# A change to a kernel

A Trainium2 kernel in raw Bass. Each change is traced through the code before it is run; then its result is given, and at the end why.

## The inputs

From the reference program:

~~~python
D_MODEL = 1024
BATCH = 1
SEQ = 512
DEPTH = 1
CTX_LEN = 256
GRID_W = 64
HEAD_DIM = 128
N_HEADS_GDN = 4
N_HEADS_RET = 4
W_GDN = N_HEADS_GDN * HEAD_DIM
W_RET = N_HEADS_RET * HEAD_DIM
MIX_WIDTH = W_GDN + W_RET
IN_COLS = 4 * W_GDN + 4 * N_HEADS_GDN + 4 * W_RET
CONV_K = 5
CHUNK = 64
D_FF = ((8 * D_MODEL + 3 * 256 - 1) // (3 * 256)) * 256
ROPE_THETA = 10000.0
ROPE_SEQ_PAIRS = 16
ROPE_ROW_PAIRS = 24
ROPE_COL_PAIRS = 24
HALF = HEAD_DIM // 2
NORM_EPS = 1e-6
DEPTH_2 = 2
D_CONV = D_MODEL
CONV_GROUPS = 8
SHORT_CONV_K = 3
D_RNN = D_MODEL
RNN_HEADS = 4
RNN_HEAD_DIM = D_RNN // RNN_HEADS
RNN_CONV_K = 4
LRU_C = 8.0
N_BRANCH = 2
D_FF_2 = 2816
D_IN = 3 * D_CONV + 2 * D_RNN + N_BRANCH * D_MODEL
SPLITS = (D_CONV, 2 * D_CONV, 3 * D_CONV, 3 * D_CONV + D_RNN, 3 * D_CONV + 2 * D_RNN)
ALPHA = (2.0 * DEPTH_2) ** 0.25
BETA = (8.0 * DEPTH_2) ** -0.25
LN_EPS = 1e-5
_drawn_inputs = setup_inputs
def setup_inputs(seed=0):
    out = dict(first_inputs(seed))
    for name, value in second_inputs(seed + 1).items():
        if name != "x":
            out[name + "_2"] = value
    return out
def setup_inputs(seed=0):
    import zlib
    import numpy as np
    out = dict(_drawn_inputs(seed))
    spreads = {}
    factors = {'gdn_norm_g': 3.252,
     'ret_norm_g': 2.932,
     'b_merge_2': 4.31,
     'rc_b_2': 3.503,
     'rg_b_2': 6.706}
    for name, (base, spread) in spreads.items():
        noise = np.random.default_rng([zlib.crc32(name.encode()), seed]).standard_normal(out[name].shape)
        drawn = base * np.exp(spread * noise) if base else spread * noise
        out[name] = jnp.asarray(drawn.astype(out[name].dtype))
    for name, factor in factors.items():
        out[name] = (out[name] * factor).astype(out[name].dtype)
    return out
~~~

## The kernel

This version passes the check below. Parts that the changes do not touch are left out, as marked.

~~~python
from contextlib import ExitStack, contextmanager
import numpy as np
import concourse.bass as bass
from concourse import mybir
F32 = mybir.dt.float32
F32R = mybir.dt.float32r
U8 = mybir.dt.uint8
ALU = mybir.AluOpType
ACT = mybir.ActivationFunctionType
P = 128
D = 1024
KT = D // P
# ... lines 13 to 27 left out
SLOTS, RAW = 4, 4
# ... lines 29 to 55 left out
FAST_FROM, FAST_UNITS = 4, 18
FAST_CHUNKS = 2 * FAST_UNITS
PRODUCTS = 7
N_DONE = N_LAYER + 2 * FAST_UNITS * (PRODUCTS - 2)
N_HIGH = N_DONE + 2 * 3
FFN_AT = [N_HEAD + KT] + [N_B1 + l * N_LAYER + n for l in range(LAYERS) for n in (0, N_LAYER - 3 * FT)]
FAST_AT = [n + 2 * FAST_FROM for n in FFN_AT]
HIGH_AT = [n + f * (FAST_UNITS * (PRODUCTS - 2) + 3) for f, n in enumerate(FAST_AT)]
COPY_AT = [f * (FAST_UNITS + 1) + f // 2 * KT for f in range(len(FAST_AT))]
assert FAST_FROM % 2 == 0 and FAST_FROM + FAST_UNITS == FT and RAW == SLOTS
# ... lines 66 to 76 left out
HALF = LAT // 2
HALVES = (slice(0, HALF), slice(HALF, LAT))
class Norm:
    def __init__(self, order, last, moments, rows, second=None):
        self.order, self.last, self.lead = order, last, KT - last
# ... lines 82 to 100 left out
    def up(self, n=1):
        self.k += n
        return self.base + self.k
# ... lines 104 to 107 left out
def rounds(engine, count, *pers):
# ... lines 109 to 115 left out
    for (t, n), (base, k) in zip(pers, starts):
# ... lines 117 to 126 left out
def build(nc, x_in, stream, ada, params, consts, masks, rope, out):
    ctx = ExitStack()
    with ctx:
        base = 1152
        KB = 1024
        def at(name, off, shape, dt=F32):
# ... lines 133 to 173 left out
        fourth_sum = at("fourth_sum", 104 * KB, [P, KT // 2, HALF])
        form_one = at("form_one", 120 * KB, [P, KT // 2, 2, HALF], F32R)
        form_three = at("form_three", 128 * KB, [P, KT // 2, 2, HALF], F32R)
# ... lines 177 to 192 left out
        form_two = at("form_two", to + 8 * KB, [P, KT // 2, 2, HALF], F32R)
# ... lines 194 to 211 left out
        gts = [[[g[0], negative[0], *g[2:6], q, *g[7:]] for g, q in zip(gt, first_queries)], gt]
# ... lines 213 to 238 left out
        s_part = sem("part")
# ... lines 240 to 246 left out
        s_cs = sem("cs")
# ... lines 248 to 250 left out
        s_done = sem("done")
# ... lines 252 to 272 left out
        s_hi = sem("hi")
# ... lines 274 to 320 left out
        s_silu = sem("silu")
# ... lines 322 to 352 left out
        s_sums = sem("sums")
# ... lines 354 to 381 left out
        sum_one, sum_two, sum_four = four(ps[4]), four(ps[5]), four(ps[6])
        form_four = acts[:, 0:KT // 2, :, HALVES[1]]
        pieces = [slice(0, KT // 4), slice(KT // 4, KT // 2)]
        in_banks = lambda b: [ps[b + i][:, :].rearrange("p (k n) -> p k n", k=KT // 4) for i in range(2)]
# ... lines 386 to 449 left out
        def _(pool):
            hi = Tally()
            def low_part(slot):
                pool.wait_ge(s_hi, hi.up())
# ... lines 454 to 495 left out
            sums, flo = Tally(), Tally()
# ... lines 497 to 503 left out
            def low_of(at, i, src):
                slot, tiles = half_slot(at, i)
                pool.wait_ge(s_hi, hi.now + i + 1)
                return nc.gpsimd.tensor_tensor(w_lo[:, slot, tiles, :], src, f32(w_hi[:, slot, tiles, :]), ALU.subtract)
            def operands(at, j, entry=None):
# ... lines 509 to 513 left out
                low_of(at, 0, raw[:, up, low_half, :]).then_inc(s_flo, 1)
                low_of(at, 2, third_sum[:, :, :]).then_inc(s_flo, 1)
                low_of(at, 4, raw[:, up, high_half, :]).then_inc(s_flo, 1)
                if entry is not None:
                    pool.wait_ge(s_cs, COPY_AT[entry] + 1)
                    for part in pieces:
                        nc.gpsimd.tensor_tensor(form_four[:, part, 1, :], fourth_sum[:, part, :],
                                                f32(form_four[:, part, 0, :]), ALU.subtract)
                pool.wait_ge(s_sums, sums.up(3))
                low_of(at, 5, raw[:, gate, high_half, :]).then_inc(s_lo, 2)
                hi.up(PRODUCTS)
            n = N_PROJ + SLOTS
            for ffn, at in enumerate(FAST_AT):
                low_parts(n, at)
                hi.up(3)
                sums.up(4)
# ... lines 530 to 532 left out
                with rounds(pool, FAST_UNITS // 2 - 1, (hi, 2 * PRODUCTS), (sums, 6), (flo, 6),
# ... lines 534 to 542 left out
        def _(pe):
# ... lines 544 to 546 left out
            def chunk(outs):
                s = slot[0] % SLOTS
                slot[0] += 1
                pe.wait_ge(s_hi, n_hi.up())
# ... lines 551 to 558 left out
                last.then_inc(s_done, 1)
# ... lines 560 to 609 left out
            def first_items():
                slots = [(slot[0] + i) % SLOTS for i in range(2)]
                slot[0] += 2
                for k in range(TILES):
                    pe.wait_ge(s_h1, k + 1)
                    for i, s in enumerate(slots):
                        if k == 0:
                            pe.wait_ge(s_hi, n_hi.up())
# ... lines 618 to 623 left out
                    for i, s in enumerate(slots):
# ... lines 625 to 630 left out
                        if k == KT - 1:
                            last.then_inc(s_done, 1)
# ... lines 633 to 694 left out
            for q in range(H):
                sl = slot[0] % SLOTS
                slot[0] += 1
                pe.wait_ge(s_hi, n_hi.up())
                pe.wait_ge(s_lo, n_lo.up())
                for n, t in enumerate((2, 3, 0, 1, 4, 5) if q == 0 else range(NC)):
# ... lines 701 to 710 left out
                    if t == NC - 1:
                        last.then_inc(s_done, 1)
# ... lines 713 to 769 left out
            def key_products(s, d, half):
                c = order[d][s]
                if half == 0:
# ... lines 773 to 775 left out
                for h in HEADS[half]:
                    keys = kT[:, h, c * P:(c + 1) * P]
                    last = mm(ps[4 * d + 3][:, h * P:(h + 1) * P], keys, keys, start=True, stop=True)
                if half == 1:
                    last.then_inc(s_kk, 1)
            def keys_queries(s, d, half):
                c = order[d][s]
                if half == 0:
                    pe.wait_ge(s_gS[d], s)
                for h in HEADS[half]:
                    last = mm(ps[4 * d + 3][:, h * P:(h + 1) * P], kT[:, h, c * P:(c + 1) * P],
                              qT[:, h, c * P - CTX:(c + 1) * P - CTX], start=True, stop=True)
                if half == 1:
                    last.then_inc(s_qk, 1)
            def keys_state(s, d, half):
                c = order[d][s]
                if half == 0:
# ... lines 793 to 797 left out
                for h in HEADS[half]:
                    last = mm(ps[4 * d + 2][:, h * P:(h + 1) * P], kT[:, h, c * P:(c + 1) * P],
                              gts[s % 2][d][11][:, h, :], start=True, stop=True)
                if half == 1:
# ... lines 802 to 846 left out
            for s in range(NCC, NC):
# ... lines 848 to 860 left out
                if s == NCC + 2:
                    for d in range(2):
                        for half in range(2):
                            key_products(0, d, half)
# ... lines 865 to 875 left out
            for s in range(NC):
                both = [(d, order[d][s], 4 * d, gts[s % 2][d]) for d in range(2)]
                for lev in range(1, 7):
                    NA = both[0][3][1]
                    for g in range(2):
# ... lines 881 to 884 left out
                        for j, h in enumerate(HEADS[g]):
# ... lines 886 to 888 left out
                            else:
                                for d in range(2):
                                    half = slice(d * P // 2, (d + 1) * P // 2)
                                    last = mm(ps[b][:, j * P + d * P // 2:j * P + (d + 1) * P // 2], NA[:, h, :],
                                              both[d][3][2][:, h, half], start=True, stop=True)
# ... lines 894 to 958 left out
            def whole_then_halves(norm, row, mean=True):
# ... lines 960 to 962 left out
                def product(h, i, between=None):
                    s, bank = slots[i], ps[norm.bank(norm.lead + i, h)][:, HALVES[h]]
                    if h == 0:
                        pe.wait_ge(s_hi, n_hi.up())
# ... lines 967 to 982 left out
            def opening(banks, high, low, n, first=0, second=None):
                slots = [(slot[0] + j) % SLOTS for j in range(SLOTS)]
                slot[0] += SLOTS
                part = lambda w, x: (lambda j, k: mm(
                    ps[banks[j]][:, :], w[:, slots[j], k, :], pair(first + k)[x],
# ... lines 988 to 990 left out
                for k in range(KT - 2):
                    pe.wait_ge(high, n.up())
                    for j in range(SLOTS - (k == 0)):
                        if k == 0:
                            pe.wait_ge(s_hi, n_hi.up())
                            if second and banks[j] in (2, 6):
                                pe.wait_ge(s_go[banks[j] // 4], 4)
# ... lines 998 to 1004 left out
                    if k == 0:
                        pe.wait_ge(s_hi, n_hi.up())
                        if second:
                            pe.wait_ge(s_go[banks[SLOTS - 1] // 4], 4)
# ... lines 1009 to 1017 left out
                for j in range(SLOTS):
# ... lines 1019 to 1026 left out
                    last.then_inc(s_done, 1)
# ... lines 1028 to 1048 left out
            def in_halves(norm, product, mean=True):
# ... lines 1050 to 1055 left out
                for i in range(norm.last):
                    pe.wait_ge(s_pre, before + (i + 1 if norm.second is None else 0))
                    product(1, i, None if i else first_sums).then_inc(s_done, 1)
            def opening_in_halves(norm, mean=True):
# ... lines 1060 to 1065 left out
                for h in range(2):
                    for k in range(KT):
                        pe.wait_ge(s_xhi, n_x.up())
                        for j in range(2):
                            if h == 0 and k == 0:
                                if j:
                                    pe.wait_ge(s_pre, n_pre.now + (norm.last - 1))
                                pe.wait_ge(s_hi, n_hi.up())
# ... lines 1074 to 1079 left out
                        for j in range(2):
                            last = part(j, k, h, w_hi, 1)
                            if h and k == KT - 1:
                                last.then_inc(s_done, 1)
                        if h == 0 and k == 3:
                            second_sums(norm, mean)
                    for j in range(2, SLOTS):
                        if h == 0:
                            pe.wait_ge(s_hi, n_hi.up())
# ... lines 1089 to 1093 left out
                        if h:
                            last.then_inc(s_done, 1)
# ... lines 1096 to 1101 left out
            def fast_unit(at, j):
                low = lambda k, x: acts[:, k, x, HALVES[0]]
                form = lambda f: (lambda k, x: f[:, k, x, :])
                moving = (low, form(form_two), form(form_three), form(form_one), lambda k, x: low(TILES // 2 + k, x), form(form_four),
# ... lines 1106 to 1110 left out
                for i in range(PRODUCTS):
                    s, tiles = half_slot(at, i)
                    x, out = moving[i], outs[i]
                    pe.wait_ge(s_hi, n_hi.up())
# ... lines 1115 to 1134 left out
                    last.then_inc(s_done, 1)
                n_comb.up(5)
            def ffn(norm, fast_at, mean=True):
                pe.wait_ge(s_prod, n_prod.up(2))
                opening_in_halves(norm, mean)
                for _ in range(FAST_FROM // 2 - 1):
# ... lines 1141 to 1143 left out
                with rounds(pe, FAST_UNITS // 2, (n_hi, 2 * PRODUCTS), (n_lo, 4), (n_prod, 2), (n_flo, 6),
# ... lines 1145 to 1149 left out
                def down_four(k, a):
# ... lines 1151 to 1156 left out
                    pe.wait_ge(s_hi, n_hi.up())
# ... lines 1158 to 1168 left out
                    last.then_inc(s_done, 1)
# ... lines 1170 to 1175 left out
                def down_one(q, n=TILES):
                    s = slot[0] % SLOTS
                    tiles = [(DOWN[4 + f // FT], f % FT) for f in range(TILES * q, TILES * q + n)]
                    pe.wait_ge(s_hi, n_hi.up())
# ... lines 1180 to 1190 left out
                    if n == TILES:
                        slot[0] += 1
                        last.then_inc(s_done, 1)
# ... lines 1194 to 1199 left out
                def product(h, _, between=None):
                    out = ps[AFTER_DOWN.bank(KT - 1, h)][:, HALVES[h]]
                    for k in range(FT):
                        s, i = slots[(k + 2) // TILES], (k + 2) % TILES
                        if h == 0 and i == 0:
                            pe.wait_ge(s_hi, n_hi.up())
# ... lines 1206 to 1210 left out
                        if h and i == TILES - 1 and k < FT - 1:
                            last.then_inc(s_done, 1)
# ... lines 1213 to 1220 left out
            n_mix = {q: Tally() for q in ("xc", "yb", "merge", "half", "gate", "row", "mg")}
            n_mix["ya"], n_mix["mlo"] = Tally(1), Tally(1 + 2 * H)
            fast = [(n_flo, 6 * FAST_UNITS), (n_slo, 6 * FAST_UNITS + 6), (n_comb, 10 * FAST_UNITS)]
            tallies = [*fast, (n_hi, N_HIGH), (n_lo, N_LAYER), (n_pre, UNITS), (n_q, ADDS), (n_s, ADDS), (n_sq, UNITS), (n_x, 48), (n_prod, 44),
                       (n_hid, 44), (n_mix["ya"], KT), (n_mix["xc"], KT), (n_mix["yb"], KT),
                       (n_mix["merge"], 2 * KT), (n_mix["mg"], 2 * KT), (n_mix["half"], KT), (n_mix["gate"], KT), (n_mix["row"], KT), (n_mix["mlo"], KT)]
            for l in layers(*tallies):
# ... lines 1228 to 1236 left out
                def head_gates(h):
                    if h:
                        pe.wait_ge(s_hg, n_mix["half"].up(2))
# ... lines 1240 to 1280 left out
                n_mix["half"].up(2)
# ... lines 1282 to 1296 left out
        def _(act):
# ... lines 1298 to 1303 left out
            loaded, used = [Tally() for _ in range(RAW)], Tally()
            def hi_part():
# ... lines 1306 to 1308 left out
                A(w_hi[:, s, :, :], raw[:, s % RAW, :, :], ACT.Copy).then_inc(s_hi, 1)
            def done():
                act.wait_ge(s_done, used.up())
                hi_part()
            chunks = lambda n: ((used, n), *((t, 16 * n // RAW) for t in loaded))
# ... lines 1314 to 1329 left out
            for k in range(KT):
# ... lines 1331 to 1335 left out
                if k % 2 == 0 and q < 4:
# ... lines 1337 to 1339 left out
                    for part in range(2):
                        last = A(slices[:, q % 2, part, :], ps[(6, 4)[q % 2] + part][:, 0:2 * P], ACT.Copy)
# ... lines 1342 to 1345 left out
            for i in range(n + 2):
                if i < n:
                    kind, h = items[i]
                    L, C = ps[2 * (i % 2)], ps[2 * (i % 2) + 1]
                    act.wait_ge(s_done, used.up())
# ... lines 1351 to 1358 left out
                    if kind in CONV:
                        off, o2 = (2, CTX + 6) if kind != "q" else (2, 2)
                        if i == 0 or (kind == "q" and h == 0):
                            z = epsc[:, 2:4]
                            A(b[:, 0:2], z, ACT.Copy)
                            if kind != "q":
                                A(b[:, CTX + 2:CTX + 4], z, ACT.Copy)
                                A(b[:, CTX + 4:CTX + 6], z, ACT.Copy)
                                A(b[:, TOK + 6:TOK + 8], z, ACT.Copy)
                            else:
                                A(b[:, LAT + 2:LAT + 4], z, ACT.Copy)
                        if kind != "q":
                            A(b[:, 2:CTX + 2], C[:, 0:CTX], ACT.Copy)
                        A(b[:, o2:o2 + LAT], L[:, :], ACT.Copy).then_inc(s_pread, 1)
                    elif kind in ROPED:
                        c, half = cbuf(i), (slice(0, P // 2), slice(P // 2, P))
                        parts = [(slice(0, CTX), C[:, 0:CTX]), (slice(CTX, TOK), L)] if kind == "rk" else [(slice(0, LAT), L)]
                        for cols, bank in parts:
                            A(b[:, cols], bank[:, :], ACT.Copy)
                            for a in range(2):
                                last = A(c[half[a], cols], bank[half[1 - a], :], ACT.Copy)
                        last.then_inc(s_pread, 1)
                    elif kind == "ab":
                        A(b[0:16, 0:CTX], C[0:16, 0:CTX], ACT.Copy)
                        A(b[0:16, CTX:TOK], L[0:16, :], ACT.Copy).then_inc(s_pread, 1)
# ... lines 1384 to 1443 left out
            def scaled_keys(s):
                for d in range(2):
# ... lines 1446 to 1451 left out
                    for h in range(H):
                        last = A(zbuf(d, s)[:, h, :], rktok[:, c, h, :], ACT.Copy, scale=zeta[:, 4 * d + h:4 * d + h + 1])
                    last.then_inc(s_rkz[d], 1)
            def first_outputs(s, d):
                c = order[d][s]
                act.wait_ge(s_rod[d], s - NCC + 1)
                A(oret[:, :, c * P - CTX:(c + 1) * P - CTX],
                  ps[4 * d + 1][:, :].rearrange("p (h n) -> p h n", h=H), ACT.Copy).then_inc(s_ro[d], 1)
            for _ in range(H - 1):
                done()
            for t in range(NC):
                if t < NC - 1:
                    act.wait_ge(s_rvt, t + 1)
                else:
                    act.wait_ge(s_done, used.up())
                A(rvtok[:, t, :], ps[t][:, :], ACT.Copy).then_inc(s_rv, 1)
# ... lines 1468 to 1493 left out
            def decayed_keys(s, d):
# ... lines 1495 to 1497 left out
                for h in range(H):
                    col = 24 * d + 4 * c + h
                    last = A(t[9][:, h, :], ktok[:, c, h, :], ACT.Copy, scale=tok[:, 5, col:col + 1])
# ... lines 1501 to 1521 left out
            def head_operand(j):
                act.wait_ge(s_yf, j + 1)
                A(acts[:, j, 0, :], (oret if j < H else ogdn)[:, j % H, :], ACT.Copy).then_inc(s_mh, 1)
            for s in range(NC):
                both = [(d, order[d][s], 4 * d, gts[s % 2][d]) for d in range(2)]
                for lev in range(1, 7):
                    for g in range(2):
                        act.wait_ge(s_gy[g], 6 * s + lev)
                        A(both[g][3][4][:, 0:2, :].rearrange("p h n -> p (h n)"), ps[4 * g][:, 0:2 * P],
                          ACT.Copy).then_inc(s_gyc[g], 1)
                        if lev == 6:
                            act.wait_ge(s_gt[g], s + 1)
                            for d in range(2):
                                last = A(both[d][3][3][:, 2 * g:2 * g + 2, :].rearrange("p h n -> p (h n)"),
                                         ps[4 * g + 2][:, 2 * d * P:2 * (d + 1) * P], ACT.Copy)
# ... lines 1537 to 1557 left out
                for d, c, b, t in both:
                    act.wait_ge(s_vp[d], s + 1)
                    for h in range(H):
                        col = 24 * d + 4 * c + h
                        last = A(t[10][:, h, :], ps[b + 3][:, h * P:(h + 1) * P], ACT.Copy,
# ... lines 1563 to 1580 left out
            def norm(n, b=None, mean=True, keep=False, ahead=(1,) * 5, result=False):
# ... lines 1582 to 1598 left out
                def tile(h, k):
                    row = ps[n.rows[h][k % 2]][:, 0:HALF]
                    shift = dict(bias=b(k)) if b else {}
                    kind = ACT.Identity if b else ACT.Copy
# ... lines 1603 to 1608 left out
                        done()
                    square(i, slice(0, LAT), i - 1 if i > 1 else 0)
                for j in range(n.last):
                    half_square(0, j)
                root(0)
                done()
                if n.last == 1:
                    for k in range(4):
                        tile(0, k)
                    half_square(1, 0)
                    done()
                    for k in range(4, KT):
                        tile(0, k)
                    done()
                else:
                    half_square(1, 0)
                    tile(0, 0)
                    tile(0, 1)
                    done()
                    half_square(1, 1)
                    for k in range(2, 5):
                        tile(0, k)
                    half_square(1, 2)
                    done()
                    for k in range(5, KT):
                        tile(0, k)
                root(1)
                for k in range(KT):
                    tile(1, k)
                qadd.up(n.adds)
            comb, sums, thirds = Tally(2), Tally(), Tally()
            def silu(j):
                A(tmp[0][:, :], ps[2 * j][:, :], ACT.Silu).then_inc(s_silu, 1)
            def hidden_high(unit):
                act.wait_ge(s_prod, 2 + prod.up())
                A(acts[:, bass.ds(unit + 8, 1), 0, :], tmp[1][:, :], ACT.Copy).then_inc(s_hh, 1)
            def plain_pair(unit):
                for j in range(2):
                    done()
                    silu(j)
                    done()
                    hidden_high(unit + j)
            def operand(at, j, i):
                gate, up = (at + 2 * j) % RAW, (at + 2 * j + 1) % RAW
                src = (raw[:, up, low_half, :], sum_two, third_sum[:, :, :], sum_one, raw[:, up, high_half, :],
                       raw[:, gate, high_half, :], sum_four)[i]
                if i == 0:
                    act.wait_ge(s_raw[up], loaded[up].up(16))
                elif i == 1:
                    act.wait_ge(s_sums, sums.up(3))
                elif i == 2:
                    act.wait_ge(s_third_sum, thirds.up())
                elif i == 5:
                    act.wait_ge(s_raw[gate], loaded[gate].up(16))
                s, tiles = half_slot(at, i)
                A(w_hi[:, s, tiles, :], src, ACT.Copy).then_inc(s_hi, 1)
            def fast_unit(unit, j, formed):
                act.wait_ge(s_done, used.now + 2)
                A(first_copy, ps[2 * j][:, HALVES[0]], ACT.Copy).then_inc(s_cs, 1)
                for i in range(4):
                    act.wait_ge(s_done, used.up())
                    formed(i)
                act.wait_ge(s_comb, comb.now + 3)
                A(tmp[0][:, HALVES[1]], tmp[0][:, HALVES[1]], ACT.Silu).then_inc(s_silu, 1)
                for i in (4, 5):
                    act.wait_ge(s_done, used.up())
                    formed(i)
                act.wait_ge(s_comb, comb.now + 4)
                A(tmp[0][:, HALVES[0]], tmp[0][:, HALVES[0]], ACT.Silu).then_inc(s_silu, 1)
                act.wait_ge(s_done, used.up())
# ... lines 1679 to 1703 stand in the diff
                        fast_unit(i * 2 + (FAST_FROM + j), j, lambda n: operand(at, 1 - j, n))
                fast_unit(FAST_FROM + FAST_UNITS - 2, 0, lambda n: operand(at, 1, n))
                slot[0] += FAST_CHUNKS
                fast_unit(FAST_FROM + FAST_UNITS - 1, 1, lambda n: hi_part() if n in (1, 3, 5, 6) else None)
            def ffn(fast_at):
                fast_units(fast_at)
                with rounds(act, 2, *chunks(SLOTS)):
                    for _ in range(SLOTS):
                        done()
                for _ in range(2 * SLOTS, FT // 2):
                    done()
            norm(AFTER_FIRST, lambda k: mod[:, 3 * KT + k, 0:1], mean=False, keep=True)
            ffn(FAST_AT[0])
            norm(AFTER_DOWN, mean=False, ahead=CHUNKS_AHEAD)
            yaf, xcf, sig, ath, m2, hg, yb, merge = (Tally() for _ in range(8))
            fast = [(comb, 10 * FAST_UNITS), (sums, 6 * FAST_UNITS + 8), (thirds, 2 * FAST_UNITS)]
            tallies = [*fast, (used, N_DONE), *((t, 16 * N_LAYER // RAW) for t in loaded), (pre, UNITS), (qadd, ADDS), (nrow, 48), (var, 6), (prod, 44),
                       (yaf, KT), (xcf, KT), (sig, H), (ath, KT), (m2, H), (hg, KT), (yb, KT), (merge, 2 * KT)]
            for l in layers(*tallies):
                lay = prm[:, C_LAY + l * L_W:C_LAY + (l + 1) * L_W]
                shift = lambda j: (lambda k: lay[:, L_LNB + KT * j + k:L_LNB + KT * j + k + 1])
                ffn(FAST_AT[2 * l + 1])
                norm(AFTER_DOWN, shift(0), ahead=CHUNKS_AHEAD)
                for f in range(KT):
                    b = 3 * (f % 2)
                    done()
                    A(mt[0][:, 0:LAT], ps[b][:, :], ACT.Copy).then_inc(s_cs, 1)
                    done()
                    done()
                    act.wait_ge(s_yaf, yaf.up())
                    A(acts[:, 8 + f, 0, :], mt[3][:, 0:LAT], ACT.Copy).then_inc(s_yah, 1)
                def split_row(h, j):
                    act.wait_ge(s_xcf, xcf.up())
                    A(acts[:, xcp(h, j), 0, :], xcb(h, j), ACT.Copy).then_inc(s_xch, 1)
                def split_h(h):
                    for j in range(2):
                        act.wait_ge(s_hg, hg.up())
                        A(acts[:, 16 + 2 * h + j, 0, :], geb(h, j), ACT.Copy).then_inc(s_ybh, 1)
                def roots():
                    act.wait_ge(s_m2, m2.up())
                    for j in range(2):
                        A(ps[4 + j][:, :], ps[4 + j][:, :], ACT.Sqrt).then_inc(s_root, 1)
                def gelus(h):
                    for j in range(2):
                        act.wait_ge(s_done, used.up())
                        if j == 0:
                            hi_part()
                        if h and j == 0:
                            roots()
                        if h > 1 and j == 0:
                            act.wait_ge(s_yb, yb.up(2))
                        A(geb(h, j), ps[2 + j][:, :], ACT.Gelu_apprx_tanh).then_inc(s_gelu, 1)
                    hi_part()
                def head_gates(h):
                    done()
                    for j in range(2):
                        f = 2 * h + j
                        A(ps[4 + j][:, :], ps[4 + j][:, :], ACT.Sigmoid, bias=lay[:, L_RGB + f:L_RGB + f + 1])
                        last = A(mt[8 + j][:, 0:LAT], ps[6 + j][:, :], ACT.Sigmoid,
                                 bias=lay[:, L_RGB + KT + f:L_RGB + KT + f + 1])
                    last.then_inc(s_sig, 1)
                    act.wait_ge(s_sig, sig.up())
                    for j in range(2):
                        f = 2 * h + j
                        A(mt[10 + j][:, 0:LAT], mt[8 + j][:, 0:LAT], ACT.Exp, scale=lay[:, L_C8 + f:L_C8 + f + 1])
                        last = A(ps[6 + j][:, :], mt[8 + j][:, 0:LAT], ACT.Tanh, scale=lay[:, L_N8 + f:L_N8 + f + 1])
                    last.then_inc(s_ath, 1)
                    act.wait_ge(s_ath, ath.up())
                    for j in range(2):
                        last = A(mt[12 + j][:, 0:LAT], mt[10 + j][:, 0:LAT], ACT.Square)
# ... lines 1774 to 1804 left out
                for m in range(KT):
                    done()
                    act.wait_ge(s_merge, merge.now + merged(m))
                    A(acts[:, 24 + m, 0, :], tmp[2 + m % 2][:, :], ACT.Copy).then_inc(s_mh, 1)
# ... lines 1809 to 1817 left out
        def _(dve):
# ... lines 1819 to 2208 left out
            done, silu, hh, out_t, prod, pre, sadd, xhi, xw, xlo = (Tally() for _ in range(10))
            hid, stat, std, sqx, qadd = Tally(1), Tally(1), Tally(1), Tally(KT), Tally(KT // 2)
            def norm(n, residual, ready, mean=True, rows=True, g=None, b=None, result=False):
# ... lines 2212 to 2225 left out
                def add_square(i, unit, tokens):
                    dve.wait_ge(s_sqx, square + (unit + 1))
# ... lines 2228 to 2243 left out
                    if rows and i < KT - 1:
                        add_row(i, HALVES[0])
                    add_square(i - 1, i - 1, HALVES[0] if i > n.lead else slice(0, LAT))
                def second_unit(j):
                    i = n.lead + j
                    dve.wait_ge(s_done, done.up(FT // 2 if n.last == 1 else 1))
                    plus_residual(i, 1, HALVES[1])
                    if rows and i < KT - 1:
                        add_row(i, HALVES[1])
                def second_square(j):
                    add_square(n.lead + j, n.lead + n.last + j, HALVES[1])
                def half(h, between):
                    tokens, stats, moments = HALVES[h], ps[STAT[h]], ps[n.moments[h]]
                    negative, factor = moments[:, 0:HALF], moments[:, HALF:LAT]
                    row = lambda k: ps[n.rows[h][k % 2]][:, 0:HALF]
                    centred = [None] * KT
                    def centre(k):
                        TT(X[:, k, tokens], X[:, k, tokens], negative, ALU.add).then_inc(s_dve, 1)
                        centred[k] = step.up()
                    def low(k):
                        dve.wait_ge(s_xw, xw.up())
                        low_part, high = acts[:, k, 1, tokens], f32(acts[:, k, 0, tokens])
                        (STT(low_part, row(k), b(k), high, ALU.add, ALU.subtract) if b else
                         TT(low_part, row(k), high, ALU.subtract)).then_inc(s_xlo, 1)
                        xlo.up()
                    dve.wait_ge(s_stat, stat.up())
                    dve.wait_ge(s_pre, pre.now)
                    if mean:
                        link(TS(negative, stats[:, 0:HALF], -1.0 / D, None, ALU.mult))
                        link(TS(tmp[0][:, tokens], stats[:, 0:HALF], -1.0 / D, None, ALU.mult))
                        link(TT(tmp[0][:, tokens], negative, tmp[0][:, tokens], ALU.mult))
                        STT(stats[:, HALF:LAT], stats[:, HALF:LAT], 1.0 / D, tmp[0][:, tokens], ALU.mult,
                            ALU.subtract).then_inc(s_var, 1)
                        centre(0)
                        centre(1)
                    between(-1)
                    dve.wait_ge(s_std, std.up())
                    link(V.reciprocal(factor, stats[:, HALF:LAT]))
                    for k in range(KT + 1):
                        if k < KT:
                            if not result and (h or k > 1):
                                dve.wait_ge(s_xlo, xlo.now)
                            elif result and KT * h + k > 1:
                                dve.wait_ge(s_xw, xw.now + (KT * h + k - 1))
                            if mean:
                                dve.wait_ge(s_dve, centred[k])
                            STT(row(k), X[:, k, tokens], g(k), factor, ALU.mult, ALU.mult).then_inc(s_nrow, 1)
                        if k and not result:
                            low(k - 1)
                        if mean and k + 2 < KT:
                            centre(k + 2)
                        between(k)
                def between(k):
                    if n.last == 1:
                        if k == 3:
                            second_unit(0)
                    elif k == -1:
                        second_unit(0)
                    elif k == 1:
                        second_unit(1)
                        second_square(0)
                    elif k == 4:
                        second_unit(2)
                        second_square(1)
                half(0, between)
                half(1, lambda k: None)
                sqx.up(n.units)
            def chunk_ready(_):
                dve.wait_ge(s_done, done.up())
            def down_ready(i):
                if i == 0:
# ... lines 2315 to 2330 stand in the diff
                    part = slice(tiles + KT // 4 * i, tiles + KT // 4 * (i + 1))
                    last = TT(total, x[:, part, HALVES[1]], subtracted(i, total), ALU.subtract)
                last.then_inc(s_sums, 1)
                sums.up()
            def bank_low(form, banks, high):
                dve.wait_ge(s_hi, high)
                for part, total in zip(pieces, in_banks(banks)):
                    last = TT(form[:, part, 1, :], total, f32(form[:, part, 0, :]), ALU.subtract)
                last.then_inc(s_slo, 1)
            def fast_hidden(ffn, x):
                at, hi = FAST_AT[ffn], Tally(HIGH_AT[ffn])
                loads = loads_before(at)
                def weight_sum(j, n):
                    gate, up = (at + 2 * j) % RAW, (at + 2 * j + 1) % RAW
                    if n == 0:
                        dve.wait_ge(s_raw[gate], loads[gate].up(16))
                        ins = TT(sum_one, raw[:, gate, low_half, :], raw[:, gate, high_half, :], ALU.add)
                    elif n == 1:
                        dve.wait_ge(s_raw[up], loads[up].up(16))
                        dve.wait_ge(s_sums, sums.now)
                        ins = TT(sum_two, sum_one, raw[:, up, low_half, :], ALU.subtract)
                    else:
                        dve.wait_ge(s_sums, sums.now)
                        ins = TT(sum_four, raw[:, up, high_half, :], sum_two, ALU.subtract)
                    ins.then_inc(s_sums, 1)
                    sums.up()
                def low_of(i, src):
                    s, tiles = half_slot(at, i)
                    dve.wait_ge(s_hi, hi.now + i + 1)
                    TT(w_lo[:, s, tiles, :], src, f32(w_hi[:, s, tiles, :]), ALU.subtract).then_inc(s_slo, 1)
                def fast_unit(unit, j, formed):
                    first, second = (ps[2 * j][:, t] for t in HALVES)
# ... lines 2363 to 2384 stand in the diff
                    dve.wait_ge(s_hid, hid.now)
                    dve.wait_ge(s_silu, silu.up(2))
                    TT(tmp[1][:, HALVES[0]], gate_one, first, ALU.mult)
                    dve.wait_ge(s_done, products + 7)
                    TT(fourth, fourth, second_sum, ALU.add).then_inc(s_comb, 1)
                    dve.wait_ge(s_comb, added + 5)
                    TT(tmp[1][:, HALVES[1]], gate_two, fourth, ALU.mult).then_inc(s_prod, 1)
                    if formed:
                        low_of(6, sum_four)
                        hi.up(PRODUCTS)
                    dve.wait_ge(s_prod, 2 + prod.up())
                    dve.wait_ge(s_hh, hh.up())
                    TT(acts[:, bass.ds(unit + 8, 1), 1, :], tmp[1][:, :],
                       f32(acts[:, bass.ds(unit + 8, 1), 0, :]), ALU.subtract).then_inc(s_hid, 1)
                    for t, n in ((done, PRODUCTS), (comb, 5), (hid, 1)):
                        t.up(n)
                half = KT // 2
                early = lambda i, _: x[:, KT // 4 * i:KT // 4 * (i + 1), HALVES[0]]
                late = lambda i, _: x[:, KT // 4 * i:KT // 4 * (i + 1), HALVES[1]]
                plain_unit(0, 0)
                bank_sum(4, x, 0, early)
                bank_sum(6, x, half, late)
                plain_unit(1, 1)
                bank_low(form_one, 4, hi.up())
                dve.wait_ge(s_sums, sums.now - 1)
                bank_sum(4, x, half, lambda i, total: total)
                bank_low(form_three, 6, hi.up())
                dve.wait_ge(s_sums, sums.now)
                for part, total in zip(pieces, in_banks(4)):
                    last = TT(fourth_sum[:, part, :], x[:, half + part.start:half + part.stop, HALVES[0]], total,
# ... lines 2415 to 2429 stand in the diff
                            (silu, 4), (comb, 10), (sums, 6), (prod, 2), (hid, 2), (hh, 2),
                            *((t, 16) for t in loads)) as i:
                    for j in range(2):
                        fast_unit(i * 2 + (FAST_FROM + j), j, True)
                fast_unit(FAST_FROM + FAST_UNITS - 2, 0, True)
                fast_unit(FAST_FROM + FAST_UNITS - 1, 1, False)
            def modulated(part):
                return lambda k, bank, t: STT(X[:, k, t], bank[:, t], mod[:, KT * part + k, 0:1], X[:, k, t],
                                              ALU.mult, ALU.add)
            done.up(N_HEAD)
            dve.wait_ge(s_res, 16)
            norm(AFTER_FIRST, modulated(2), chunk_ready, mean=False, rows=False,
                 g=lambda k: coef[:, 2, k:k + 1], b=lambda k: mod[:, 3 * KT + k, 0:1])
            fast_hidden(0, plain_x)
            norm(AFTER_DOWN, modulated(5), down_ready, mean=False, g=lambda k: prm[:, C_FING + k:C_FING + k + 1])
            yah, xch, ybh, sig, ath, root, mg, gelu = (Tally() for _ in range(8))
            yaf, xcf, m2, hg, merges = (Tally() for _ in range(5))
            ya, mlo, mh = Tally(1), Tally(1 + 2 * H), Tally(1 + 2 * H)
            tallies = [(done, N_DONE), (sqx, UNITS), (stat, 6), (std, 6), (xw, 48), (silu, 44 + 2 * FAST_UNITS), (hh, 44),
                       (comb, 10 * FAST_UNITS), (sums, 6 * FAST_UNITS + 8),
                       (out_t, 11), (prod, 44), (pre, UNITS), (qadd, ADDS), (sadd, ADDS), (cs, KT + 2 * FAST_UNITS + 2), (yah, KT),
                       (xch, KT), (ybh, KT), (sig, H), (ath, KT), (root, KT), (mg, 2 * KT), (mh, KT),
                       (gelu, KT), (yaf, KT), (xcf, KT), (m2, H), (hg, KT), (merges, 2 * KT), (ya, KT), (mlo, KT), (hid, 44),
                       (xlo, 48), (step, LAYER_STEPS)]
            def scaled_x():
                dve.wait_ge(s_xlo, xlo.now)
                for k in range(KT):
                    last = TS(X[:, k, :], X[:, k, :], ALPHA, None, ALU.mult)
                last.then_inc(s_dve, 1)
                step.up()
            def ln(j):
                c = lambda base: (lambda k: lay[:, base + KT * j + k:base + KT * j + k + 1])
                return dict(g=c(L_LNG), b=c(L_LNB))
            half_of = lambda k, bank, t: STT(X[:, k, t], bank[:, t], 0.5, X[:, k, t], ALU.mult, ALU.add)
            all_of = lambda k, bank, t: TT(X[:, k, t], X[:, k, t], bank[:, t], ALU.add)
            for l in layers(*tallies):
                lay = prm[:, C_LAY + l * L_W:C_LAY + (l + 1) * L_W]
                fast_hidden(2 * l + 1, X)
                scaled_x()
                norm(AFTER_DOWN, half_of, down_ready, **ln(0))
                scaled_x()
                par = lambda c: lay[:, c:c + 1]
                link(V.memset(mt[1][:, 0:2], 0.0))
                for f in range(KT):
                    b = 3 * (f % 2)
                    dve.wait_ge(s_cs, cs.up())
                    dve.wait_ge(s_done, done.up(2))
                    link(TT(mt[1][:, 2:LAT + 2], mt[0][:, 0:LAT], ps[b + 1][:, :], ALU.mult))
                    y = mt[2][:, 0:LAT]
                    link(TS(y, mt[1][:, 0:LAT], par(L_SC + f), None, ALU.mult))
                    for a in (1, 2):
                        link(STT(y, mt[1][:, a:LAT + a], par(L_SC + KT * a + f), y, ALU.mult, ALU.add))
                    dve.wait_ge(s_done, done.up())
                    dve.wait_ge(s_ya, ya.now)
                    TT(mt[3][:, 0:LAT], y, ps[b + 2][:, :], ALU.mult).then_inc(s_yaf, 1)
                    dve.wait_ge(s_yaf, yaf.up())
                    dve.wait_ge(s_yah, yah.up())
                    TT(acts[:, 8 + f, 1, :], mt[3][:, 0:LAT], f32(acts[:, 8 + f, 0, :]), ALU.subtract).then_inc(s_ya, 1)
                    ya.up()
                def gated_conv(m):
                    dve.wait_ge(s_mg, mg.up())
                    TT(gates[m % 3][0], gates[m % 3][0], ps[conv_bank(m)][:, :], ALU.mult).then_inc(s_merge, 1)
                    mg.up()
                def merge_rnn(m, chunks):
                    g, b = gates[m % 3], tmp[2 + m % 2][:, :]
                    dve.wait_ge(s_mg, mg.base + 2 * m + 2)
                    dve.wait_ge(s_done, done.up(chunks))
                    link(TT(g[1], g[1], ps[rnn_bank(m)][:, :], ALU.mult))
                    dve.wait_ge(s_mlo, mlo.now)
                    TT(b, g[0], g[1], ALU.add).then_inc(s_merge, 1)
                    dve.wait_ge(s_merge, merges.now + merged(m))
# ... lines 2501 to 2503 left out
                def filter_row(h, j):
                    f, y = 2 * h + j, xcb(h, j)
                    dve.wait_ge(s_done, done.now + (5 * h + j if h else j + 1))
# ... lines 2507 to 2581 left out
    at = [0]
# ... lines 2583 to 2646 left out
    for at, name in ((C_DTB, "gdn_dt_bias"), (C_ALOG, "gdn_a_log"), (C_RETL, "ret_decay_logit")):
# ... lines 2648 to 2656 left out
        for at, name in ((L_SC, "sc_w_2"), (L_RC, "rc_w_2"), (L_RCB, "rc_b_2"), (L_RGB, "rg_b_2"),
                         (L_BM, "b_merge_2"), (L_LNG, "ln_g_2"), (L_LNB, "ln_b_2"), (L_AP, "a_param_2")):
# ... lines 2659 to 2714 left out
~~~

## The check

Each version is built for the chip and then run in the instruction-level simulator with its race detector on. The run must end, and the outputs must be finite and agree with the reference within bounds. A version can fail by a data race, a semaphore race, a deadlock, NaN or inf, wrong values, a read of memory that it has not written, or a refusal by the build. The simulator fills memory that was never written with NaN and refuses most reads of bytes that still belong to an earlier tile.

## Change 1, to the kernel above

~~~diff
--- before.py
+++ after.py
@@ -1679,25 +1679,32 @@
                 formed(6)
                 hidden_high(unit)
                 comb.up(5)
+            def sum_high(form, banks, n):
+                act.wait_ge(s_sums, sums.up(n))
+                for part, total in zip(pieces, in_banks(banks)):
+                    last = A(form[:, part, 0, :], total, ACT.Copy)
+                last.then_inc(s_hi, 1)
             def fast_units(at):
                 for unit in range(0, FAST_FROM - 2, 2):
                     plain_pair(unit)
-                for form, banks, n in ((form_one, 4, 1), (form_three, 6, 1), (form_two, 4, 2)):
-                    act.wait_ge(s_sums, sums.up(n))
-                    for part, total in zip(pieces, in_banks(banks)):
-                        last = A(form[:, part, 0, :], total, ACT.Copy)
-                    last.then_inc(s_hi, 1)
-                for j in range(2):
-                    for half in range(2):
-                        act.wait_ge(s_done, used.up())
-                        for i in range(4 * j + 2 * half, min(4 * j + 2 * half + 2, PRODUCTS)):
-                            operand(at, 0, i)
-                        if half == 0:
-                            silu(j)
-                        else:
-                            if j:
-                                A(form_four[:, :, 0, :], fourth_sum[:, :, :], ACT.Copy).then_inc(s_cs, 1)
-                            hidden_high(FAST_FROM - 2 + j)
+                sum_high(form_one, 4, 1)
+                sum_high(form_three, 6, 1)
+                act.wait_ge(s_done, used.up())
+                silu(0)
+                operand(at, 0, 0)
+                act.wait_ge(s_done, used.up())
+                hidden_high(FAST_FROM - 2)
+                sum_high(form_two, 4, 2)
+                for i in (1, 2, 3):
+                    operand(at, 0, i)
+                act.wait_ge(s_done, used.up())
+                silu(1)
+                for i in (4, 5):
+                    operand(at, 0, i)
+                act.wait_ge(s_done, used.up())
+                operand(at, 0, 6)
+                A(form_four[:, :, 0, :], fourth_sum[:, :, :], ACT.Copy).then_inc(s_cs, 1)
+                hidden_high(FAST_FROM - 1)
                 with rounds(act, FAST_UNITS // 2 - 1, (prod, 2), (used, 2 * PRODUCTS), (comb, 10), (sums, 6),
                             (thirds, 2), *((t, 16) for t in loaded)) as i:
                     for j in range(2):
@@ -2315,16 +2322,20 @@
                     dve.wait_ge(s_done, done.up(FT // 2))
                 elif i > 3:
                     dve.wait_ge(s_out, out_t.up())
-            def plain_unit(unit, j):
+            def plain_product(j):
                 dve.wait_ge(s_hid, hid.now)
                 dve.wait_ge(s_silu, silu.up())
                 dve.wait_ge(s_done, done.up(2))
                 TT(tmp[1][:, :], tmp[0][:, :], ps[2 * j + 1][:, :], ALU.mult).then_inc(s_prod, 1)
+            def plain_low(unit):
                 dve.wait_ge(s_prod, 2 + prod.up())
                 dve.wait_ge(s_hh, hh.up())
                 TT(acts[:, bass.ds(unit + 8, 1), 1, :], tmp[1][:, :],
                    f32(acts[:, bass.ds(unit + 8, 1), 0, :]), ALU.subtract).then_inc(s_hid, 1)
                 hid.up()
+            def plain_unit(unit, j):
+                plain_product(j)
+                plain_low(unit)
             cs, comb, sums = Tally(), Tally(2), Tally()
             def bank_sum(banks, x, tiles, subtracted):
                 for i, total in enumerate(in_banks(banks)):
@@ -2363,22 +2374,22 @@
                     third_out, fourth = ps[7][:, HALVES[j]], ps[2 * j + 1][:, 0:HALF]
                     gate_one, gate_two = (tmp[0][:, t] for t in HALVES)
                     products, added = done.now, comb.now
-                    if formed:
-                        weight_sum(1 - j, 0)
-                        weight_sum(1 - j, 1)
                     dve.wait_ge(s_done, products + 2)
                     dve.wait_ge(s_cs, cs.up())
                     TT(second_sum, second, first_copy, ALU.add).then_inc(s_comb, 1)
                     if formed:
-                        weight_sum(1 - j, 2)
-                        low_of(1, sum_two)
+                        weight_sum(1 - j, 0)
+                        weight_sum(1 - j, 1)
                     dve.wait_ge(s_done, products + 3)
                     dve.wait_ge(s_comb, added + 1)
                     TT(third, third_out, second_sum, ALU.add).then_inc(s_comb, 1)
+                    if formed:
+                        weight_sum(1 - j, 2)
                     dve.wait_ge(s_done, products + 4)
                     dve.wait_ge(s_comb, added + 2)
                     TT(gate_two, fourth, third, ALU.add).then_inc(s_comb, 1)
                     if formed:
+                        low_of(1, sum_two)
                         low_of(3, sum_one)
                     dve.wait_ge(s_done, products + 6)
                     TT(gate_one, third_out, second_sum, ALU.add).then_inc(s_comb, 1)
@@ -2415,15 +2426,16 @@
                               ALU.subtract)
                 last.then_inc(s_sums, 1)
                 sums.up()
+                plain_unit(FAST_FROM - 2, 0)
                 bank_low(form_two, 4, hi.up())
                 dve.wait_ge(s_slo, ffn * 3 * (FAST_UNITS + 1) + 3)
                 for n in range(3):
                     weight_sum(0, n)
-                plain_unit(FAST_FROM - 2, 0)
                 low_of(1, sum_two)
                 low_of(3, sum_one)
-                plain_unit(FAST_FROM - 1, 1)
+                plain_product(1)
                 low_of(6, sum_four)
+                plain_low(FAST_FROM - 1)
                 hi.up(PRODUCTS)
                 cs.up()
                 with rounds(dve, FAST_UNITS // 2 - 1, (done, 2 * PRODUCTS), (hi, 2 * PRODUCTS), (cs, 2),
~~~

### Trace

1. Hunks in order.
   - ACT `fast_units`: the form loop becomes `sum_high`. Form one and form three come first, then `silu(0)`, `operand(at, 0, 0)`, `hidden_high(FAST_FROM - 2)`, then form two, operands 1-3, `silu(1)`, operands 4-5, operand 6, form four, `hidden_high(FAST_FROM - 1)`. Touched, among others: `s_hi`, `s_sums`, `s_done`, `s_silu`, `s_cs`, `s_hh`, `w_hi`, the forms, PSUM 4-7.
   - DVE `plain_unit`: split into `plain_product` and `plain_low`.
   - DVE `fast_unit`: the three `weight_sum` calls and `low_of(1, ...)` move later; they touch `sum_one`, `sum_two`, `sum_four` in banks 4, 5, 6 and `s_sums`, `s_slo`.
   - DVE prologue: `plain_unit(FAST_FROM - 2, 0)` moves before `bank_low(form_two, 4, hi.up())`, and `low_of(6, sum_four)` moves between the product and the low part of unit 3.

2. ACT slot reuse. Before, the four `s_done` waits released operands 0-1, 2-3, 4-5 and 6. Products 0-6 fill 3.5 slots, two to a slot, as the old pairing shows. Now the first wait releases operand 0, the second operands 1, 2 and 3, the third 4 and 5, the fourth 6. Operand 1 comes later than before; operands 2 and 3 still follow the second wait. No `w_hi` half is overwritten earlier than its chunk's completion.

3. `tmp[0]` and the silu order. `silu(1)` overwrites `tmp[0]`, which `plain_product(0)` reads. Is that read finished? ACT issues `hidden_high(FAST_FROM - 2)` first, which does `act.wait_ge(s_prod, 2 + prod.up())`, and `s_prod` is raised by that product. Closed. `tmp[1]` for unit 3 is written by `plain_product(1)` after `dve.wait_ge(s_hid, hid.now)`, which covers the earlier low part; the high copy's read precedes it through `s_hh`.

4. `s_sums` counts. In the prologue the increments are: 1 `bank_sum(4, ...)`, 2 `bank_sum(6, ...)`, 3 the second `bank_sum(4, ...)`, 4 `fourth_sum`, 5 to 7 the weight sums. ACT waits 1, 2, then 4 for form two, then `operand` 1 waits 4 + 3 = 7. The numbers still match their producers.

5. `s_hi` counts. Every user counts from `HIGH_AT[f]`, call it B. Both `sum_high` and `operand` end in `.then_inc(s_hi, 1)`. Old ACT order: B+1 form one, B+2 form three, B+3 form two, B+4 operand 0, B+5 operand 1. New order: B+1 form one, B+2 form three, B+3 operand 0, B+4 form two, B+5 operand 1, up to B+10 operand 6. The total stays at ten, so `N_HIGH` holds. Two numbers have changed places.

6. Who waits for the swapped numbers? Pool does `low_of(at, 0, ...)` at `hi.now + 0 + 1` = B+4 after `hi.up(3)`. Operand 0 is now B+3, so that wait is only later than needed. DVE `low_of(1, sum_two)` waits 3 + 1 + 1, B+5, still operand 1; `low_of(3, ...)` waits B+7, still operand 3; `low_of(6, ...)` waits B+10. These all hold.

7. The remaining waiter is `bank_low(form_two, 4, hi.up())`. The two earlier `bank_low` calls took B+1 and B+2, so this takes B+3. Its body is `dve.wait_ge(s_hi, high)` and then `TT(form[:, part, 1, :], total, f32(form[:, part, 0, :]), ALU.subtract)`, reading plane 0 of form two. Under the old order B+3 was the form two copy itself. Now B+3 is operand 0, and the copy raises B+4.

8. Does another wait order the copy before that read? DVE now runs `plain_unit(FAST_FROM - 2, 0)` just before it. That unit waits `s_hid`, `s_silu`, `s_done`, `s_prod` and `s_hh`. The last ACT event among these is `hidden_high(FAST_FROM - 2)`, the `s_hh` increment. On ACT, `sum_high(form_two, 4, 2)` comes after that `hidden_high`. Completing `s_hh` says nothing of the later copies. The `s_sums` wait goes from DVE to ACT, the other direction. Nothing printed makes DVE wait for B+4 before the read.

9. Timing, first FFN. When `s_hh` is raised, operand 0 is already complete, as it precedes `hidden_high` on the same queue, so B+3 is already met. DVE runs the low subtraction of the hidden tile and then `bank_low`, while ACT, with `s_sums` already at 4, issues its two form two copies. The two streams run side by side. DVE reads `form_two[:, part, 0, :]` while ACT writes it, with no edge between them, on every pass through `fast_hidden`.

10. PSUM banks. The ACT copies read `in_banks(4)`, banks 4 and 5, and DVE `bank_low` reads the same totals. The Trainium skill's PSUM page says two engines in one bank and quadrant at once collide, reads against reads included. The old B+3 wait kept them apart; now nothing does.

11. The following writes. `dve.wait_ge(s_slo, ffn * 3 * (FAST_UNITS + 1) + 3)` covers DVE's own `bank_low` results only. `weight_sum(0, 0)` then writes `sum_one` in bank 4 and `weight_sum(0, 1)` writes `sum_two` in bank 5. Formerly `s_slo` also implied that ACT's copy had finished, through B+3. That implication has gone, so DVE may overwrite totals that ACT is still copying.

12. Steady-state moves in `fast_unit`. `weight_sum(1 - j, 2)` now follows the `third` addition. ACT's `formed(1)` waits for three sums, and DVE gets there through `s_done` products + 2 and + 3 and `s_cs`, which ACT raised before `formed(0)`. On the printed lines the current unit's products use weights formed earlier, so no cycle appears; some of the PE lines are left out. In the prologue, operand 1 waits for sums that DVE issues after `bank_low`, which does not wait on operand 1. No hang is seen before the point in step 8.

13. Forecast. The certain fault is the swapped `s_hi` order: DVE's wait of B+3 is met by operand 0, and the form two plane and banks 4 and 5 are then accessed by ACT and DVE without order. Wrong values may follow, but the race detector should meet the unordered pair first. The increments stay on one queue in fixed order, so this is a data race rather than a semaphore race.

Verdict before the run: it fails with a data race (chance of passing: 4 in 100).

### Result

The version failed with a data race.

~~~text
PsumBankConflict: PSUM bank conflict (core 0): DVE READ(ps4) and the earlier Activation READ(ps4) both use PSUM bank 4, partitions 0-31, and nothing orders them: the earlier instruction is Activation instruction #621 and engine DVE is only synchronized with Activation instructions through #620.
Prior Instruction I-17155 : ACT Activation wait:S[sums]>=4 out=[dt.float32r@form_two_110_set:[[2048, 128], [512, 2], [1, 256]]] in=[dt.float32@ps4_set:[[512, 128], [1, 512]], 0, 1, 0] func=ActivationFunctionType.Copy 
Current Instruction I-21443 : DVE TensorTensor wait:S[hi]>=52 out=[dt.float32r@form_two_110_set+256:[[2048, 128], [512, 2], [1, 256]]] in=[dt.float32@ps4_set:[[512, 128], [1, 512]], dt.float32@form_two_110_set:[[2048, 128], [512, 2], [1, 256]]] op=AluOpType.subtract 
~~~

## Trying a fix

Step 7 found this fault. The message's DVE wait `S[hi]>=52` is B+3, now operand 0. Activation #621 is the form two copy reading `ps4`; DVE is ordered only through #620, likely step 8's `hidden_high`. The wait must be B+4, with the tally left at B+3.

~~~diff
--- before.py
+++ after.py
@@ -2428,5 +2428,5 @@
                 sums.up()
                 plain_unit(FAST_FROM - 2, 0)
-                bank_low(form_two, 4, hi.up())
+                bank_low(form_two, 4, hi.up() + 1)
                 dve.wait_ge(s_slo, ffn * 3 * (FAST_UNITS + 1) + 3)
                 for n in range(3):
~~~

Waiting for B+4 orders both form two copies before DVE reads plane 0 and banks 4 and 5, and before the weight sums overwrite them. The tally still ends at B+3, so later waits keep B+5, B+7 and B+10. ACT needs only `s_sums` 4 and the finished product for that copy, so no cycle arises. The moved sums in `fast_unit`, beside left-out PE and load lines, remain the main risk. Chance of passing: 88 in 100.

The patched version passed the check.

The run confirms that waiting for B+4 clears the message; the patched version was not run on a chip. The patch cures the fault and gives up no part of the change. The forecast's "ACT needs only `s_sums` 4 and the finished product" is too narrow: two `act.wait_ge(s_done, used.up())` and the `s_raw` wait of operand 0 also stand before that copy. Pool's operand 0 wait still takes B+4, later than needed. No run tested the moved `fast_unit` lines alone.

## Why change 1 failed

The deciding rule comes from the code: a wait is met by the increments up to its value, whichever instruction raises them, and does not cover what the engine that raises them issues after them. The bank rule comes from the message and the PSUM page. Before the change, the third value was the form two copy's own increment, which protected both the plane and the banks.

A chip could give wrong results where the two reads overlap in time (not run): the PSUM page measures ScalarE and VectorE reads of one bank and quadrant raising `PSUM_COLLISION` with wrong data. The subtraction could also read `form_two` before it is written.

The trace in hindsight. The trace's forecast was right, by the true cause. Steps 5 to 8 decided it.

Step 5 is loose in "Every user counts from `HIGH_AT[f]`": only DVE's tally is printed so; Pool starts from `Tally()` and PE counts `n_hi`, running counts that have to reach the same B there.

Step 7 is false in "The remaining waiter": PE's `pe.wait_ge(s_hi, n_hi.up())` also waits on this counter, once for each product. Step 6 leaves out Pool's `low_of` for operands 2, 4 and 5, whose values B+6, B+8 and B+9 are unchanged.

Step 12 rested partly on left-out PE lines; the patched version keeps those moves, so its no-hang doubt is settled in the simulator.

To carry over. When instructions that raise one shared counter are reordered on an engine, list which instruction raises each value and recheck every wait by value: an unchanged total proves nothing about what each value means.
